# A change to a kernel

A Trainium2 kernel in raw Bass. Each change is traced through the code before it is run; then its result is given, and at the end why.

## The inputs

From the reference program:

~~~python
D_MODEL = 1024
BATCH = 1
SEQ = 512
DEPTH = 1
N_META = 16
EPS = 1e-6
DA_HEADS = 4
DA_HEAD_DIM = 64
DA_V_DIM = 2 * DA_HEAD_DIM
DA_WIDTH = DA_HEADS * DA_V_DIM
ROPE_THETA = 500000.0
ROPE_DIM = DA_HEAD_DIM // 4
Q_BLOCK = 128
GLA_HEADS = 4
GLA_DK = 64
GLA_DV = 128
GLA_WIDTH = GLA_HEADS * GLA_DV
GLA_GATE_RANK = 16
GLA_TAU = 16.0
GLA_CHUNK = 64
MIX_WIDTH = DA_WIDTH + GLA_WIDTH
IN_SIZES = (DA_HEADS * 2 * DA_HEAD_DIM, DA_HEADS * 2 * DA_HEAD_DIM, DA_WIDTH, GLA_HEADS * GLA_DK, GLA_HEADS * GLA_DK, GLA_WIDTH, GLA_WIDTH, GLA_GATE_RANK, GLA_GATE_RANK)
IN_WIDTH = sum(IN_SIZES)
PEER_HEADS = 8
PEER_NKEYS = 128
PEER_EXPERTS = PEER_NKEYS * PEER_NKEYS
PEER_KEY_DIM = 128
PEER_TOPK = 16
PEER_BLOCK = 256
POOL_WINDOWS = (2, 4, 8, 16)
N_POOL_GROUPS = 4
D_POOL = D_MODEL // 2
POOL_GROUP = D_POOL // N_POOL_GROUPS
N_HEADS = 8
D_LAT = D_MODEL // 8
N_IDX_HEADS = 8
D_IDX = 32
INDEX_SCALE = (N_IDX_HEADS ** -0.5) * (D_IDX ** -0.5)
ATTN_SCALE = D_LAT ** -0.5
def setup_inputs(seed=0):
    out = dict(first_inputs(seed))
    for name, value in second_inputs(seed + 1).items():
        if name != "x":
            out[name + "_2"] = value
    return out
def setup_inputs(seed=0):
    import zlib
    import numpy as np
    out = dict(_drawn_inputs(seed))
    spreads = {}
    factors = {'gla_norm_w': 2.697, 'b_gate_2': 8.0, 'kv_norm_g_2': 3.579}
    for name, (base, spread) in spreads.items():
        noise = np.random.default_rng([zlib.crc32(name.encode()), seed]).standard_normal(out[name].shape)
        drawn = base * np.exp(spread * noise) if base else spread * noise
        out[name] = jnp.asarray(drawn.astype(out[name].dtype))
    for name, factor in factors.items():
        out[name] = (out[name] * factor).astype(out[name].dtype)
    return out
~~~

## The kernel

This version passes the check below. Parts that the changes do not touch are left out, as marked.

~~~python
import collections
import itertools
import math
from contextlib import ExitStack
import numpy as np
import concourse.bass as bass
from concourse import mybir
F32 = mybir.dt.float32
F32R = mybir.dt.float32r
BF16 = mybir.dt.bfloat16
U32 = mybir.dt.uint32
ALU = mybir.AluOpType
ACT = mybir.ActivationFunctionType
AX = mybir.AxisListType
P = 128
D = 1024
KD = D // P
T = 512
NT = T // P
META = 16
TM = META + T
HM = TM // 2
BANK = 512
NBANK = 8
SLAB = 2
SLOTS = 4
# ... lines 27 to 29 left out
DA_HEADS, DA_DIM, DA_V = 4, 64, 128
# ... lines 31 to 36 left out
CONSTS = {}
# ... lines 38 to 81 left out
        self.eng, self.sem, self.n = eng, sem, 0
        self.turn, self.per_turn = None, 0
# ... lines 84 to 89 left out
        self.turn, self.per_turn, self.start = turn, per_turn, self.n
# ... lines 91 to 93 left out
        self.turn = None
SEMAPHORES = []
class Scope:
# ... lines 97 to 100 left out
    def sem(self, name):
        sem = self.nc.alloc_semaphore(f"{self.name}_{name}")
        SEMAPHORES.append(sem)
        return sem
    def block(self):
        return self.ctx.enter_context(self.nc.Block())
class WeightRing:
    def __init__(self, s, side="left"):
        self.raw = s.sb("w_raw", [P, SLOTS, SLAB, BANK], side=side)
        self.hi = s.sb("w_hi", [P, SLOTS, SLAB, BANK], F32R, side=side)
        self.lo = s.sb("w_lo", [P, SLOTS, SLAB, BANK], F32R, side=side)
        self.next = 0
        self.landed = [s.sem(f"w_landed{k}") for k in range(SLOTS)]
# ... lines 114 to 117 left out
    def open_raw(self, pool):
        pool.sem_inc(self.raw_free, SLOTS)
    def open_slots(self, pe):
        pe.sem_inc(self.slot_free, SLOTS - 1)
    def load(self, sp, n, slot, src, parts=None):
        sp.wait_ge(self.raw_free, n + 1)
        width = src.shape[2]
        sp.dma_start(self.raw[:, slot, :src.shape[1], :width], src).then_inc(self.landed[slot], 16)
    def round_hi(self, act, n, slot, turn, width=BANK, rows=SLAB):
# ... lines 127 to 137 left out
def split_products(pe, out, lhs, rhs, start, stop, skip=False, frees=None):
    first = pe.matmul(out, lhs[0], rhs[0], start=start, stop=False, skip_group_check=skip)
    if frees is not None:
        first.then_inc(frees, 1)
# ... lines 142 to 145 left out
AHEAD, REST = slice(0, SLOTS - 1), slice(SLOTS - 1, None)
class Gemm:
    def __init__(self, s, ring, bank, name="", banks=NBANK):
        self.ring, self.bank, self.banks = ring, bank, banks
        self.tile_done, self.bank_free = s.sem(name + "tile_done"), s.sem(name + "bank_free")
        self.slab0, self.tile0 = ring.next, 0
    def plan(self, blocks, turns=1):
# ... lines 153 to 181 left out
    def on_sync(self, sp, b, turn=0, part=slice(None)):
# ... lines 183 to 185 left out
    def on_scalar(self, act, b, turn=0, part=slice(None)):
        for i in range(b["slabs"])[part]:
            n = b["slab0"] + i
            self.ring.round_hi(act, n + turn * b["per"][0], n % SLOTS,
                               n // SLOTS + turn * (b["per"][0] // SLOTS), b["width"])
    def on_gpsimd(self, pool, b, turn=0, part=slice(None)):
# ... lines 192 to 194 left out
    def on_tensor(self, pe, b, turn=0, between=None, ready=None):
        ring = self.ring
        for i in range(b["slabs"]):
            n = b["slab0"] + i
            pe.wait_ge(ring.lo_ready, n + 1 + turn * b["per"][0])
            for kk in range(SLAB):
                kt = i * SLAB + kk
                if ready:
                    ready(kt)
                first, final = kt == 0, kt == b["ktiles"] - 1
                for j, m in enumerate(b["ms"]):
                    n_tile = b["tile0"] + j
                    if first:
                        pe.wait_ge(self.bank_free, n_tile + 1 + turn * b["per"][1])
                    frees = ring.slot_free if kk == 0 and j == 0 else None
                    out = self.bank[:, n_tile % self.banks, :]
                    wh, wl = ring.hi[:, n % SLOTS, kk, :], ring.lo[:, n % SLOTS, kk, :]
                    if b["kind"] == "rows":
                        w = (wh[:, 0:b["width"]], wl[:, 0:b["width"]])
                        last = split_products(pe, out[:, 0:b["width"]], b["x"](kt, m), w, first, final, frees=frees)
                    else:
                        c = slice(m[0] * P, (m[0] + 1) * P)
                        x = b["x"](kt, m[1])
                        last = split_products(pe, out[:, 0:x[0].shape[-1]], (wh[:, c], wl[:, c]), x, first, final,
                                              frees=frees)
                    if final:
                        last.then_inc(self.tile_done, 1)
            if between:
                between(i)
    def take(self, eng, b, use, turn=0):
# ... lines 225 to 228 left out
class RowStats:
# ... lines 230 to 239 left out
    def on_scalar(self, act, ready):
        for j in range(self.tiles + 1):
            if j < self.tiles:
                t = self.order[j]
                ready(act, t)
                if j:
                    act.wait_ge(self.squared, j)
                src, n = self.tile(t)
                act.activation(self.junk[0:n, :], src, ACT.Square, accum_out=self.ss[0:n, t:t + 1])\
                    .then_inc(self.squared, 1)
            if j:
                t = self.order[j - 1]
                n = self.tile(t)[1]
                act.wait_ge(self.meaned, j)
                act.activation(self.root[0:n, t:t + 1], self.ss[0:n, t:t + 1], ACT.Sqrt).then_inc(self.rooted, 1)
# ... lines 255 to 268 left out
class NormColumns:
    def __init__(self, s, rows, meta, gain_col, hi, lo, ident, bank, xs=None, junk=None,
                 gain_landed=None, turn=0, meta_first=False):
        self.turn, self.meta_first = turn, meta_first
        self.gain_landed = gain_landed
        self.stats = RowStats(s, rows, meta, junk=junk)
        self.meta, self.gain, self.hi, self.lo, self.ident, self.bank = meta, gain_col, hi, lo, ident, bank
        self.xs = s.sb("n_xs", [P, self.stats.tiles, D]) if xs is None else xs
        self.mtmp = s.sb("n_mtmp", [P, KD, META]) if meta is not None else None
        self.scaled, self.turned = s.sem("n_scaled"), s.sem("n_turned")
        self.hi_done, self.done = s.sem("n_hi"), s.sem("n_done")
# ... lines 280 to 284 left out
    def on_scalar(self, act, ready, between=None, after_1=None):
        self.stats.on_scalar(act, ready)
        if between:
            between()
        if self.gain_landed is not None:
            act.wait_ge(self.gain_landed, 16)
        for k in range(KD):
            act.wait_ge(self.turned, k + 1)
            act.activation(self.hi[:, k, self.cols], self.bank[:, (k + self.turn) % NBANK, :], ACT.Copy,
                           scale=self.gain[:, k:k + 1]).then_inc(self.hi_done, 1)
            if k == 1 and after_1:
                after_1()
    def on_vector(self, dve, chain, between=None):
        def scale(t):
            src, n = self.stats.tile(t)
# ... lines 300 to 309 left out
        for k in range(KD):
            dve.wait_ge(self.hi_done, k + 1)
            dve.scalar_tensor_tensor(self.lo[:, k, self.cols], self.bank[:, (k + self.turn) % NBANK, :], self.gain[:, k:k + 1],
                                     self.hi[:, k, self.cols].bitcast(F32), ALU.mult, ALU.subtract)\
                .then_inc(self.done, 1)
        if self.meta is not None and not self.meta_first:
            dve.wait_ge(self.turned, KD + 1)
            self.take_meta(dve, chain, 0).then_inc(self.done, 1)
    def take_meta(self, dve, chain, b):
        src = self.bank[:, b, 0:KD * META].rearrange("p (k m) -> p k m", k=KD)
        gain = self.gain[:, :].unsqueeze(2).to_broadcast([P, KD, META])
        chain(dve.tensor_tensor(self.mtmp[:, :, :], src, gain, ALU.mult))
        hi = self.hi[:, :, 0:META]
# ... lines 323 to 326 left out
    def on_tensor(self, pe):
        def turn_token(t, k):
            last = pe.transpose(self.bank[:, (k + self.turn) % NBANK, t * P:(t + 1) * P],
                                self.xs[:, t, k * P:(k + 1) * P], self.ident)
            if t == NT - 1:
                last.then_inc(self.turned, 1)
        def turn_meta(b):
            for k in range(KD):
                last = pe.transpose(self.bank[:, b, k * META:(k + 1) * META],
                                    self.xs[0:META, NT, k * P:(k + 1) * P], self.ident[0:META, 0:META])
            return last
        if self.meta_first:
            pe.wait_ge(self.scaled, 1)
            turn_meta(NBANK - 1).then_inc(self.meta_turned, 1)
        for t in range(NT):
            pe.wait_ge(self.scaled, t + 1 + self.meta_first)
            for k in range(KD - self.meta_first):
                turn_token(t, k)
        if self.meta_first:
            pe.wait_ge(self.meta_done, 1)
            for t in range(NT):
                turn_token(t, KD - 1)
        elif self.meta is not None:
            pe.wait_ge(self.scaled, NT + 1)
            pe.wait_ge(self.done, 1)
            turn_meta(0).then_inc(self.turned, 1)
def phase_project_1(nc, bank, const, io, life):
    with ExitStack() as ctx:
        s = Scope(nc, ctx, "p1")
        FW, BW = 0, 1
        GK = GLA_HEADS * GLA_DK
# ... lines 358 to 361 left out
        gemm = Gemm(s, ring, bank, banks=5)
# ... lines 363 to 366 left out
        km, kmT = s.sb("km", [P, 2, META]), w2_bias[0:META, 0:GK]
# ... lines 368 to 374 left out
        S = {n: s.sem(n) for n in names}
        ident = const[:, CONSTS["ident"][0]:CONSTS["ident"][1]]
# ... lines 377 to 400 left out
        def columns(kt, half):
            c = slice(half * HM, (half + 1) * HM)
            return xh[:, kt, c], xl[:, kt, c]
# ... lines 404 to 442 left out
        def _(act):
# ... lines 444 to 452 left out
            norm.on_scalar(act, lambda e, t: e.wait_ge(x_landed[t], 16),
                           lambda: gemm.on_scalar(act, blocks[0], 0, AHEAD))
            round_to(gv_b["slab0"])
            for i, (n, ts) in enumerate(groups):
                act.wait_ge(S["y_done"], i + 1)
                act.activation(e[0:n, ts, :], e[0:n, ts, :], ACT.Exp, scale=-1.0).then_inc(S["e_done"], 1)
# ... lines 459 to 471 left out
            act.activation(km[:, :, :], bank[:, SIDE, 64:64 + 2 * META].rearrange("p (m c) -> p m c", m=2), ACT.Exp,
                           scale=-1.0).then_inc(S["grown"], 1)
# ... lines 474 to 478 left out
            for g in range(4):
                act.wait_ge(S["k_turned"], g + 1)
                act.activation(ksT[:, g, :, :].rearrange("p t c -> p (t c)"), bank[:, SIDE + 1 + g % 2, :], ACT.Copy)\
                    .then_inc(S["k_taken"], 1)
            act.wait_ge(S["k_turned"], 5)
            act.activation(kmT[:, :], bank[0:META, SIDE + 1, 0:GK], ACT.Copy).then_inc(S["k_taken"], 1)
            act.wait_ge(S["decayed"], 1)
            for i in range(4):
                round_to(v_b["slab0"] + i + 2)
                if i == 0:
                    act.wait_ge(S["kv_done"], 1)
                    for m in range(2):
                        last = act.activation(st[:, m, 0, :], bank[:, SIDE, m * GLA_DV:(m + 1) * GLA_DV], ACT.Copy,
                                              scale=decay_m[:, m:m + 1])
                    last.then_inc(S["kv_taken"], 1)
                for n in (2 * i, 2 * i + 1):
                    d, cp, half = chunk_units[n]
                    act.wait_ge(S["kv_done"], n + 2)
                    for j in range(2):
                        for m in range(2):
# ... lines 499 to 502 left out
                            last = act.activation(st[:, g, to, :],
                                                  bank[:, SIDE + (n + 1) % 3, (j * 2 + m) * GLA_DV:(j * 2 + m + 1) * GLA_DV],
                                                  ACT.Copy, scale=decay[:, g, ch:ch + 1])
                    last.then_inc(S["kv_taken"], 1)
            round_to(gr_b["slab0"] + SLOTS - 1)
        @block.tensor
        def _(pe):
            ring.open_slots(pe)
            pe.wait_ge(c_landed, 16)
            norm.on_tensor(pe)
            gemm.on_tensor(pe, zT_b, ready=lambda kt: pe.wait_ge(norm.done, max(kt + 1, 2)))
            gemm.on_tensor(pe, gq_b)
            pe.wait_ge(S["w2_landed"], 16 * 4)
            pe.wait_ge(gemm.bank_free, gemm.freed(zT_b))
            for t, n in tiles:
                if t >= 2:
                    pe.wait_ge(S["y_taken"], t - 1)
                cols = slice(META + t * P, META + (t + 1) * P) if t < NT else slice(0, META)
                pe.matmul(bank[0:n, SIDE + 1 + t % 2, :], L["zT"][rows96, 0, cols], w2[rows96, :], start=True, stop=True)\
                    .then_inc(S["z_done"], 1)
            gemm.on_tensor(pe, gk_b)
            gemm.on_tensor(pe, gv_b)
# ... lines 525 to 544 left out
            gemm.on_tensor(pe, q_b)
            pe.wait_ge(S["grown"], 5)
            for g in range(4):
# ... lines 548 to 550 left out
                for t in range(NT):
                    last = pe.transpose(bank[:, SIDE + 1 + g % 2, t * P:(t + 1) * P], ks[:, g, t * P:(t + 1) * P], ident)
                last.then_inc(S["k_turned"], 1)
            pe.wait_ge(S["km_done"], 1)
            pe.wait_ge(S["k_taken"], 4)
            for m in range(2):
                last = pe.transpose(bank[0:META, SIDE + 1, m * P:(m + 1) * P], km[:, m, :], ident)
            last.then_inc(S["k_turned"], 1)
            def within_chunks(t):
# ... lines 560 to 563 left out
                for d in range(2):
                    for hd in range(GLA_HEADS):
                        g, hp = 2 * d + hd // 2, hd % 2
                        r = slice(hp * GLA_DK, (hp + 1) * GLA_DK)
                        cols = slice((2 * d + hd // 2) * P, (2 * d + hd // 2 + 1) * P)
# ... lines 569 to 571 left out
            gemm.on_tensor(pe, k_b, between=within_chunks)
            def meta_state():
                pe.wait_ge(S["mid_taken"], 1)
                pe.wait_ge(gemm.bank_free, gemm.freed(gv_b))
# ... lines 576 to 581 left out
            def chunk_state(n):
# ... lines 583 to 587 left out
                for i in range(2):
                    t = 2 * half + i
                    r = slice(cp * CHUNK, (cp + 1) * CHUNK)
# ... lines 591 to 602 left out
            gemm.on_tensor(pe, v_b, between=states_after)
            def outputs(u):
# ... lines 605 to 611 left out
                for m in range(2):
                    hd = 2 * m + hp
                    r = slice(hp * GLA_DK, (hp + 1) * GLA_DK)
                    cols = slice(m * GLA_DV, (m + 1) * GLA_DV)
# ... lines 616 to 618 left out
                    for cp in range(2):
                        ch = 2 * t + cp
                        out = bank[cp * CHUNK:(cp + 1) * CHUNK, b, cols]
                        toks = slice(ch * CHUNK, (ch + 1) * CHUNK)
# ... lines 623 to 632 left out
            gemm.on_tensor(pe, gr_b, between=outputs_after)
        @block.vector
        def _(dve):
            chain = Chain(dve, vec)
            gemm.open_banks(dve)
            dve.memset(w2[96:P, :], 0.0).then_inc(S["zeroed"], 1)
            norm.on_vector(dve, chain)
            def take(b):
# ... lines 641 to 646 left out
                gemm.take(dve, b, use)
            def rotate(x, t0, t1, n):
# ... lines 649 to 656 left out
                dve.tensor_tensor(x1, r[0], r[1], ALU.subtract)
# ... lines 658 to 672 left out
            for i, (n, ts) in enumerate(groups):
                dve.wait_ge(S["ln_done"], i + 1)
                dve.scalar_tensor_tensor(y[0:n, ts, :], y[0:n, ts, :], 0.0, e[0:n, ts, :], ALU.min, ALU.subtract)\
# ... lines 676 to 678 left out
            dve.wait_ge(gemm.bank_free, gemm.freed(gk_b))
            for g in range(4):
                m = g % 2
                dve.wait_ge(S["grown"], g + 1)
                dve.scalar_tensor_tensor(qs[:, g, :], L["gqk"][:, m, META:TM], GLA_DK ** -0.5, qs[:, g, :],
                                         ALU.mult, ALU.mult)
                dve.tensor_tensor(ks[:, g, :], L["gqk"][:, 2 + m, META:TM], ks[:, g, :], ALU.mult)\
# ... lines 686 to 699 left out
            dve.tensor_tensor(km[:, :, :], km[:, :, :], L["gqk"][:, 2:4, 0:META], ALU.mult).then_inc(S["km_done"], 1)
            take(q_b)
            dve.wait_ge(gemm.bank_free, gemm.freed(q_b))
# ... lines 703 to 716 left out
            dve.wait_ge(gemm.bank_free, gemm.freed(k_b))
# ... lines 718 to 744 left out
def phase_diff_attention(nc, bank, const, io, life):
    with ExitStack() as ctx:
        s = Scope(nc, ctx, "da")
        q, k, km, v, vm, mix, mix_g, gr = (life[n] for n in ("q", "k", "k_m", "v", "v_m", "mix", "mix_g", "gr"))
        qT = s.sb("qT", [P, DA_HEADS, T])
        kT = s.sb("kT", [P, DA_HEADS, TM])
        norm_w, sq = s.sb("norm_w", [P, GLA_DV]), s.sb("sq", [P, NT * GLA_HEADS, GLA_DV])
        ss, root = s.sb("ss", [P, NT * GLA_HEADS]), s.sb("root", [P, NT * GLA_HEADS])
        p = s.sb("p", [P, 2, 2, TM])
        a = s.sb("a", [P, 2, TM])
        aT = s.sb("aT", [P, 2, T])
        aTm = s.sb("aTm", [META, 2, P])
        nmax, total, inv = s.sb("nmax", [P, 4]), s.sb("total", [P, 4]), s.sb("inv", [P, 4])
        lam_in = s.sb("lam_in", [P, 4, DA_DIM])
# ... lines 759 to 767 stand in the diff
        vec = s.sem("vector_steps")
        ident = const[:, CONSTS["ident"][0]:CONSTS["ident"][1]]
        turns = [(hd, t) for hd in range(DA_HEADS) for t in range(NT)]
        def pair(r, c):
            return 2 * c
        def scores_of(r, c):
            return bank[:, pair(r, c):pair(r, c) + 2, :].rearrange("p b n -> p (b n)")[:, 0:TM]
        O_BANK, M_BANK, W_BANK = 4, 5, 6
        block = s.block()
        @block.sync
        def _(sp):
            for n, name in enumerate(("da_lambda_q1", "da_lambda_k1", "da_lambda_q2", "da_lambda_k2")):
                sp.dma_start(lam_in[:, n, :], io[name].to_broadcast([P, DA_DIM])).then_inc(in_landed, 16)
# ... lines 781 to 786 stand in the diff
            act.activation(gr[:, :, :], gr[:, :, :], ACT.Silu).then_inc(gated, 1)
            act.wait_ge(mean, 1)
            act.activation(root[:, :], ss[:, :], ACT.Sqrt).then_inc(rooted, 1)
            act.wait_ge(lam_done, 1)
            act.activation(lam[:, :], lam_sum[:, :], ACT.Exp).then_inc(lam_exp, 1)
            for r in range(len(turns) + 3):
                if r >= 3:
# ... lines 794 to 797 left out
                    act.activation(aTm[:, e % 2, :], bank[0:META, M_BANK, 0:P], ACT.Copy)
                    act.activation(aT[:, e % 2, :], bank[:, W_BANK + e % 2, :], ACT.Copy).then_inc(aT_ready, 1)
                if r < len(turns):
                    for c in range(2):
                        u = 2 * r + c
                        act.wait_ge(maxed, u + 1)
                        if r >= 2:
                            act.wait_ge(diffed, r - 1)
                        act.activation(p[:, r % 2, c, :], scores_of(r, c), ACT.Exp,
                                       bias=nmax[:, u % 4:u % 4 + 1], accum_out=total[:, u % 4:u % 4 + 1])\
# ... lines 808 to 828 stand in the diff
                    for c in range(2):
                        u = 2 * r + c
                        if r:
                            pe.wait_ge(exped, u - 1)
                        cc = slice(c * DA_DIM, (c + 1) * DA_DIM)
                        b = pair(r, c)
                        pe.matmul(bank[:, b, :], qT[cc, hd, t * P:(t + 1) * P], kT[cc, hd, 0:BANK],
                                  start=True, stop=True)
                        pe.matmul(bank[:, b + 1, 0:TM - BANK], qT[cc, hd, t * P:(t + 1) * P],
                                  kT[cc, hd, BANK:TM], start=True, stop=True).then_inc(scored, 1)
                if 2 <= r <= len(turns) + 1:
# ... lines 840 to 842 left out
                    pe.transpose(bank[0:META, M_BANK, 0:P], a[:, e % 2, 0:META], ident)
                    for kt in range(NT):
                        last = pe.transpose(bank[:, W_BANK + e % 2, kt * P:(kt + 1) * P],
                                            a[:, e % 2, META + kt * P:META + (kt + 1) * P], ident)
# ... lines 847 to 853 left out
                    o = bank[:, O_BANK, 0:DA_V]
                    pe.matmul(o, aTm[:, e % 2, :], vm[:, hd * DA_V:(hd + 1) * DA_V], start=True, stop=False)
                    for kt in range(NT):
                        last = pe.matmul(o, aT[:, e % 2, kt * P:(kt + 1) * P],
                                         v[:, kt, hd * DA_V:(hd + 1) * DA_V], start=False, stop=kt == NT - 1)
                    last.then_inc(o_done, 1)
# ... lines 860 to 865 stand in the diff
            dve.wait_ge(in_landed, 16 * 4)
            for n in range(2):
                chain(dve.tensor_tensor(lam_prod[:, n, :], lam_in[:, 2 * n, :], lam_in[:, 2 * n + 1, :], ALU.mult))
            dve.tensor_reduce(lam_sum[:, :], lam_prod[:, :, :], AX.X, ALU.add).then_inc(lam_done, 1)
            dve.wait_ge(lam_exp, 1)
            chain(dve.tensor_tensor(lam[:, 0:1], lam[:, 1:2], lam[:, 0:1], ALU.subtract))
            chain(dve.tensor_scalar(lam[:, 0:1], lam[:, 0:1], -LAM_INIT, None, ALU.add))
            def weigh_linear(r):
                n, t = r, r // GLA_HEADS
                o = mix_g[:, t, r % GLA_HEADS * GLA_DV:(r % GLA_HEADS + 1) * GLA_DV]
                last = dve.scalar_tensor_tensor(o, o, root[:, n:n + 1], norm_w[:, :], ALU.mult, ALU.mult)
# ... lines 877 to 893 stand in the diff
            chain(dve.reciprocal(root[:, :], root[:, :]))
            def take_output(e):
                hd, t = turns[e]
                dve.wait_ge(o_done, e + 1)
                dve.tensor_copy(mix[:, t, hd * DA_V:(hd + 1) * DA_V], bank[:, O_BANK, 0:DA_V])\
# ... lines 899 to 924 left out
                    weigh_linear(r)
class TurnColumns:
    def __init__(self, s, source, hi, lo, ident, bank, name="t_"):
        self.source, self.hi, self.lo, self.ident, self.bank = source, hi, lo, ident, bank
        self.turned, self.hi_done, self.done = s.sem(name + "turned"), s.sem(name + "hi"), s.sem(name + "done")
# ... lines 930 to 945 stand in the diff
def phase_mix_out(nc, bank, const, io, life):
    dead = list(SEMAPHORES)
    SEMAPHORES.clear()
    with ExitStack() as ctx:
        s = Scope(nc, ctx, "mo")
# ... lines 951 to 954 left out
        gemm = Gemm(s, ring, bank)
        x_landed = s.sem("x_landed")
        norm_w = s.sb("norm_w", [P, DA_V])
        sq = s.sb("sq", [P, NT * DA_HEADS, DA_V])
        ss, root = s.sb("ss", [P, NT * DA_HEADS]), s.sb("root", [P, NT * DA_HEADS])
        w_landed, squared, mean, rooted, weighed, vec = (
            s.sem("norm_w_landed"), s.sem("squared"), s.sem("mean"), s.sem("rooted"), s.sem("weighed"),
            s.sem("vector_steps"))
        ident = const[:, CONSTS["ident"][0]:CONSTS["ident"][1]]
        first, second = range(KD // 2), range(KD // 2, KD)
        HALF_K = KD // 2
        def source(k, t):
            rows, k = (mix_g, k) if k < HALF_K else (mix, k - HALF_K)
            return rows[:, t, k * P:(k + 1) * P]
        turn = TurnColumns(s, source, xh, xl, ident, bank)
        def part(c0):
            return dict(kind="rows", slab=lambda i, _: weight_slab(io["w_out"], (i + HALF_K // SLAB) % (KD // SLAB), c0),
                        width=BANK, ktiles=KD, x=lambda kt, m: (xh[:, kt, m * P:(m + 1) * P], xl[:, kt, m * P:(m + 1) * P]),
                        meta=False, c0=c0)
        blocks = gemm.plan([part(0), part(BANK)])
        block = s.block()
        @block.sync
        def _(sp):
            sp.dma_start(norm_w[:, :], io["da_subln_w"].to_broadcast([P, DA_V])).then_inc(w_landed, 16)
            for n, b in enumerate(blocks):
                gemm.on_sync(sp, b)
                if n == 0:
                    sp.dma_start(x_in[:, :, :], io["x"].rearrange("(t p) d -> p t d", p=P)).then_inc(x_landed, 16)
        @block.gpsimd
        def _(pool):
            ring.open_raw(pool)
            for b in blocks:
                gemm.on_gpsimd(pool, b)
# ... lines 988 to 1000 stand in the diff
        @block.tensor
# ... lines 1002 to 1014 stand in the diff
            chain = Chain(dve, vec)
            gemm.open_banks(dve)
            turn.on_vector(dve, first)
            dve.wait_ge(squared, 1)
            chain(dve.tensor_reduce(ss[:, :], sq[:, :, :], AX.X, ALU.add))
            dve.tensor_scalar(ss[:, :], ss[:, :], 1.0 / DA_V, EPS, ALU.mult, ALU.add).then_inc(mean, 1)
            dve.wait_ge(w_landed, 16)
# ... lines 1022 to 1024 left out
            for t in range(NT):
                for hd in range(DA_HEADS):
                    o = mix[:, t, hd * DA_V:(hd + 1) * DA_V]
                    n = t * DA_HEADS + hd
# ... lines 1029 to 1032 left out
            for b in blocks:
                gemm.take(dve, b, lambda j, m, got: dve.tensor_tensor(
                    h[:, m, b["c0"]:b["c0"] + BANK], got, x_in[:, m, b["c0"]:b["c0"] + BANK], ALU.add))
VALUE_BANKS = (0, 1, 2, 3, 6, 7)
RAW, RING = 4, 3
# ... lines 1038 to 1050 left out
def expert_stream():
    first = [("query", n) for n in range(8)] + [("up", n) for n in range(8)]
    second = [("query", n) for n in range(8, 12)] + [("up", n) for n in range(8, 16)]
    third = [("query", n) for n in range(12, HP)] + [("up", n) for n in range(16, PEER_KEYS)]
    return first + second + third + [("down", n) for n in range(PEER_KEYS)]
# ... lines 1056 to 1061 left out
def phase_peer(nc, bank, const, io, life):
    with ExitStack() as ctx:
# ... lines 1064 to 1077 left out
        ident = const[:, CONSTS["ident"][0]:CONSTS["ident"][1]]
# ... lines 1079 to 1090 left out
        with ExitStack() as first:
            f = Scope(nc, first, "pp")
            gain = f.sb("gain", [P, KD])
            keys = f.sb("keys", [P, HP, PEER_KEYS])
            qT = f.sb("qT", [P, 2, T])
# ... lines 1096 to 1106 left out
            norm = NormColumns(f, h, None, gain, xh, xl, ident, bank, gain_landed=gain_landed, turn=A_BANK)
# ... lines 1108 to 1114 left out
        names = ("keys_landed", "w_hi", "w_lo", "item_done", "taken", "scored", "score_taken", "vector_steps",
                 "sc_used", "shifted", "exped", "hot_done", "hot_used", "picked", "turned", "gpsimd_steps",
                 "hot_ready", "spread", "spread_taken", "gated", "h_hi", "h_lo", "rows_done",
                 "rows_added", "keys_ready", "blank", "zeroed", "scattered", "places_ready", "h_own_ready", "macs")
        S = {n: s.sem(n) for n in names}
# ... lines 1120 to 1123 left out
        w_landed = [s.sem(f"w_landed{k}") for k in range(RAW)]
# ... lines 1125 to 1138 left out
        def on_sync(sp):
            def load(i):
# ... lines 1141 to 1143 left out
                if kind == "query":
                    src = io["peer_w_q"].rearrange("(k p) n -> p k n", p=P)[:, :, n * P:(n + 1) * P]
                    dst = raw[:, i % RAW, :].rearrange("p (k j) -> p k j", k=KD)
                else:
                    src, dst = io["peer_u" if kind == "up" else "peer_v"][n, :, :], raw[:, i % RAW, :]
                sp.dma_start(dst, src).then_inc(w_landed[i % RAW], 16)
# ... lines 1150 to 1260 left out
        def on_scalar(act, ahead):
            def split_hi(i):
                act.wait_ge(w_landed[i % RAW], 16 * (i // RAW + 1))
                if i >= RING:
                    act.wait_ge(S["item_done"], i - RING + 1)
                act.activation(wh[:, i % RING, :], raw[:, i % RAW, :], ACT.Copy).then_inc(S["w_hi"], 1)
            def take_item(i):
                kind, n = stream[i]
                act.wait_ge(S["item_done"], i + 1)
                if kind == "query":
                    if n >= 2:
                        act.wait_ge(S["scored"], n - 1)
                    act.activation(qT[:, n % 2, :], bank[:, A_BANK + i % 2, :], ACT.Copy).then_inc(S["taken"], 1)
# ... lines 1274 to 1296 left out
            def split_hidden(n):
# ... lines 1298 to 1302 left out
                act.activation(hh[:, n % 4, :], a_in[:, n % 4, :], ACT.Copy).then_inc(S["h_hi"], 1)
# ... lines 1304 to 1320 left out
        def on_tensor(pe):
            def across(i):
# ... lines 1323 to 1326 left out
                for kt in range(KD):
                    c = slice(kt * P, (kt + 1) * P)
                    if i == 0:
                        pe.wait_ge(norm.done, kt + 1)
# ... lines 1331 to 1343 left out
            def turn_picks():
# ... lines 1345 to 1348 left out
                last.then_inc(S["turned"], 1)
# ... lines 1350 to 1382 left out
        def on_vector(dve, ahead, own, weigh):
            chain = Chain(dve, S["vector_steps"])
            made = itertools.count()
            def split_lo():
                i = next(made)
                dve.wait_ge(S["w_hi"], i + 1)
                dve.tensor_tensor(wl[:, i % RING, :], raw[:, i % RAW, :], wh[:, i % RING, :].bitcast(F32),
                                  ALU.subtract).then_inc(S["w_lo"], 1)
# ... lines 1391 to 1510 left out
            dve.wait_ge(S["turned"], 1)
# ... lines 1512 to 1543 left out
POOL_GROUPS, POOL_D = 4, 512
AH, LAT = 8, 128
IDX_H, IDX_D = 8, 32
# ... lines 1547 to 1571 left out
class SecondPlan:
    def __init__(self):
# ... lines 1574 to 1577 left out
        self.banks, self.before = {}, {}
        holder, turn = {}, 0
        for i, (kind, n) in enumerate(items):
            if kind in ROWS:
                half = n // (len([e for e in items if e[0] == kind]) // 2)
                first = 4 * (half if kind == "wo" else 1 - half)
# ... lines 1584 to 1607 left out
def phase_second(nc, bank, io, life):
    with ExitStack() as ctx:
# ... lines 1610 to 1613 left out
        def over(name, first, shape, dt=F32):
# ... lines 1615 to 1656 left out
        scale, conv_w = s.sb("scale", [P, POOL_GROUPS]), s.sb("conv_w", [P, 3, POOL_GROUPS])
# ... lines 1658 to 1673 left out
        S = {n: s.sem(n) for n in names}
        w_landed = [s.sem(f"w_landed{k}") for k in range(RAW)]
        taken_by = {"act": S["act_taken"], "dve": S["dve_taken"]}
        ident = const[:, CONSTS["ident"][0]:CONSTS["ident"][1]]
# ... lines 1678 to 1693 left out
        I_BANK, C_BANK, M_BANK = 4, 6, 7
# ... lines 1695 to 1713 left out
        def on_sync(sp):
            def tile_columns(w, c0, n):
                return w.rearrange("(k p) n -> p k n", p=P)[:, :, c0:c0 + n]
            def load(i):
# ... lines 1718 to 1721 left out
                if kind in ROWS:
                    w, per = (io["w_o"], 4) if kind == "wo" else (io["w_down"], KF // 2)
                    src = weight_slab(w, n % per, n // per * BANK)
                elif kind == "index":
                    src = tile_columns(io["w_index"], n * P, P)
                elif kind == "latent":
                    src = tile_columns(io["w_latent"], 0, LAT)
                elif kind == "weigh":
                    src = tile_columns(io["w_latent"], LAT, IDX_H)
                elif kind in PAIRS:
                    src = tile_columns(io["w_a" if kind == "ya" else "w_c"], 2 * n * P, 2 * P)
                elif kind == "yb":
                    src = tile_columns(io["w_b"], n * P, P)
                elif kind in ("silu", "up"):
                    src = tile_columns(io["w_gate_up"], n // 2 * BANK + (kind == "up") * 2 * P + n % 2 * P, P)
                else:
                    first = {"u": 0, "q": 512, "cb": 1960, "cc": 1960 + 512, "cu": 1960 + 1024, "gate": 3496}[kind]
                    src = tile_columns(w2, first + n * P, P)
                k = src.shape[1]
                sp.dma_start(raw[:, i % RAW, 0:width(i)].rearrange("p (k n) -> p k n", k=k), src)\
                    .then_inc(w_landed[i % RAW], 16)
# ... lines 1743 to 1768 left out
        def on_gpsimd(pool):
# ... lines 1770 to 1779 left out
            for g in range(POOL_GROUPS):
                src, lo = u[:, g, :], 0
                for j in range(g + 1):
# ... lines 1783 to 1785 left out
                    src = dst
# ... lines 1787 to 1802 left out
        def split_hi(act, i):
            act.wait_ge(w_landed[i % RAW], 16 * (i // RAW + 1))
# ... lines 1805 to 1811 left out
        def on_scalar(act):
            def take(i):
# ... lines 1814 to 1826 left out
                elif kind == "weigh":
                    act.activation(wiT[:, :], got[0:IDX_H, :], ACT.Copy).then_inc(S["act_taken"], 1)
                else:
# ... lines 1830 to 1834 left out
                    if len(banks) == 2:
                        act.activation(dst[:, 0:HM], got[:, 0:HM], ACT.Copy)
                        act.activation(dst[:, HM:TM], bank[:, banks[1], 0:HM], ACT.Copy).then_inc(S["act_taken"], 1)
                    else:
                        act.activation(dst, got, ACT.Copy).then_inc(S["act_taken"], 1)
            def relu(n):
# ... lines 1841 to 1844 left out
                first = I_BANK + 2 * (hd % 2)
                pair = bank[:, first:first + 2, :].rearrange("p b n -> p (b n)")
                act.activation(rel[:, n % 2, 0:seen(t)], pair[:, 0:seen(t)], ACT.Relu).then_inc(S["relued"], 1)
            def attend(n):
# ... lines 1849 to 1854 left out
                if 3 <= n <= NP + 2:
                    e = n - 3
                    t = pairs[e][0]
                    act.wait_ge(S["turned"], e + 1)
# ... lines 1859 to 1863 left out
                if n < NP:
                    t = pairs[n][0]
                    act.wait_ge(S["maxed"], n + 1)
                    if n >= 3:
                        act.wait_ge(S["turned"], n - 2)
# ... lines 1869 to 1902 left out
            for k in range(KD):
                act.wait_ge(S["x_turned"], k + 1)
                act.activation(xh[:, k, tokens], bank[:, k, :], ACT.Copy, scale=gain[:, k:k + 1]).then_inc(S["x_hi"], 1)
            act.wait_ge(S["small_landed"], 16 * 5)
            for i in range(N):
# ... lines 1908 to 1916 left out
                if i == at["q", 1]:
                    c_stats.on_scalar(act, lambda e, t: e.wait_ge(S["c_rows"], 1))
                if i == at["q", 4]:
                    act.wait_ge(S["c_back"], 1)
                    act.activation(cT[:, META:TM], bank[:, C_BANK, :], ACT.Copy)
                    act.activation(cT[:, 0:META], bank[:, M_BANK, 0:META], ACT.Copy).then_inc(S["c_ready"], 1)
# ... lines 1923 to 1928 left out
                if i == at["yb", 0]:
                    act.wait_ge(S["conv_done"], 1)
                    act.wait_ge(S["o_lo"], NP)
                    act.activation(vh[:, :, :], conv, ACT.Copy).then_inc(S["conv_hi"], 1)
                if kind == "yc":
                    for d in (2 * n, 2 * n + 1):
                        act.wait_ge(S["summed_c"], d + 1)
                        act.activation(mh[:, d, :], m_sum[:, d, :], ACT.Copy).then_inc(S["m_hi"], 1)
                if (kind, n) == ("wo", 7):
                    norm_2.on_scalar(act, lambda e, t: e.wait_ge(S["h_done"], t + 1))
                if kind == "up":
                    act.wait_ge(S["hidden"], n + 1)
                    act.activation(ah[:, n, :], hid[:, n % 2, :], ACT.Copy).then_inc(S["a_hi"], 1)
            last_stats.on_scalar(act, lambda e, t: e.wait_ge(S["h_done"], NT + t + 1))
        def on_tensor(pe):
            def across(i, after):
# ... lines 1945 to 1949 left out
                xs_h, xs_l, first = columns_of(kind)
# ... lines 1951 to 1969 left out
                else:
# ... lines 1971 to 1976 left out
                    for kt in range(KD):
# ... lines 1978 to 1982 left out
                        if (kind, n) == ("silu", 0):
                            pe.wait_ge(norm_2.done, kt + 1)
# ... lines 1985 to 2008 left out
            def attend(n):
# ... lines 2010 to 2026 left out
                if 2 <= n <= NP + 1:
# ... lines 2028 to 2036 left out
                    last.then_inc(S["turned"], 1)
# ... lines 2038 to 2057 left out
            for i in range(N):
# ... lines 2059 to 2087 left out
                if i == at["q", 3]:
# ... lines 2089 to 2091 left out
                    pe.transpose(bank[:, M_BANK, 0:META], cm[:, :], ident[0:META, 0:META]).then_inc(S["c_back"], 1)
# ... lines 2093 to 2100 left out
        def lower(dve, i):
            dve.wait_ge(S["w_hi"], i + 1)
            dve.tensor_tensor(wl[:, i % RING, 0:width(i)], raw[:, i % RAW, 0:width(i)],
                              wh[:, i % RING, 0:width(i)].bitcast(F32), ALU.subtract).then_inc(S["w_lo"], 1)
# ... lines 2105 to 2116 left out
        def on_vector(dve):
# ... lines 2118 to 2160 left out
            def attend(n):
                if n >= 4:
# ... lines 2163 to 2166 left out
                    dve.tensor_tensor(ol[:, hd, cols], bank[:, O_BANK, 0:P], oh[:, hd, cols].bitcast(F32),
                                      ALU.subtract).then_inc(S["o_lo"], 1)
# ... lines 2169 to 2251 left out
            for k in range(KD):
                dve.wait_ge(S["x_hi"], k + 1)
                dve.scalar_tensor_tensor(xl[:, k, tokens], bank[:, k, :], gain[:, k:k + 1],
                                         xh[:, k, tokens].bitcast(F32), ALU.mult, ALU.subtract).then_inc(S["x_done"], 1)
# ... lines 2256 to 2258 left out
            for i in range(N):
# ... lines 2260 to 2262 left out
                if i == 1:
                    dve.wait_ge(S["x_turned"], KD + 1)
                    src = bank[:, I_BANK, 0:KD * META].rearrange("p (k m) -> p k m", k=KD)
# ... lines 2266 to 2330 left out
        bank = whole.enter_context(nc.psum_tensor("bank", [P, NBANK, BANK], F32))
# ... lines 2332 to 2419 left out
def kernel(**inputs):
# ... lines 2421 to 2424 left out
    for name, a in layouts({n: np.asarray(a) for n, a in inputs.items()}).items():
        a = np.ascontiguousarray(a)
        arrays[f"in_{name}"] = a
        io[name] = nc.dram_tensor(f"in_{name}", a.shape, mybir.dt.from_np(a.dtype), kind="ExternalInput").ap()
    for name, shape in SCRATCH.items():
        io[name] = nc.dram_tensor(f"scratch_{name}", shape, F32, kind="Internal").ap()
    io["out"] = nc.dram_tensor("out", (T, D), F32, kind="ExternalOutput").ap()
# ... lines 2432 to 2434 left out
~~~

## The check

Each version is built for the chip and then run in the instruction-level simulator with its race detector on. The run must end, and the outputs must be finite and agree with the reference within bounds. A version can fail by a data race, a semaphore race, a deadlock, NaN or inf, wrong values, a read of memory that it has not written, or a refusal by the build. The simulator fills memory that was never written with NaN and refuses most reads of bytes that still belong to an earlier tile.

## Change 1, to the kernel above

~~~diff
--- before.py
+++ after.py
@@ -759,9 +759,10 @@
         lam_prod = s.sb("lam_prod", [P, 2, DA_DIM])
         lam_sum, lam = s.sb("lam_sum", [P, 2]), s.sb("lam", [P, 2])
         in_landed = s.sem("in_landed")
-        cols_ready, w_landed = s.sem("cols_ready"), s.sem("norm_w_landed")
+        q_ready, k_ready, w_landed = s.sem("q_ready"), s.sem("k_ready"), s.sem("norm_w_landed")
         squared, mean, rooted, gated = s.sem("squared"), s.sem("mean"), s.sem("rooted"), s.sem("gated")
-        tp, lam_exp, lam_done = s.sem("transposed"), s.sem("lam_exp"), s.sem("lam_done")
+        q_turned, k_turned = s.sem("q_turned"), s.sem("k_turned")
+        lam_exp, lam_done = s.sem("lam_exp"), s.sem("lam_done")
         scored, maxed, exped, pair_done = s.sem("scored"), s.sem("maxed"), s.sem("exped"), s.sem("pair_done")
         diffed, a_turned, aT_ready = s.sem("diffed"), s.sem("a_turned"), s.sem("aT_ready")
         o_done, o_taken = s.sem("o_done"), s.sem("o_taken")
@@ -781,6 +782,9 @@
             sp.dma_start(norm_w[:, :], io["gla_norm_w"].to_broadcast([P, GLA_DV])).then_inc(w_landed, 16)
         @block.scalar
         def _(act):
+            for hd in range(DA_HEADS):
+                act.wait_ge(q_turned, hd + 1)
+                act.activation(qT[:, hd, :], bank[:, hd, :], ACT.Copy, scale=DA_DIM ** -0.5).then_inc(q_ready, 1)
             act.activation(sq[:, :, :].rearrange("p (t h) v -> p t h v", t=NT),
                            mix_g[:, :, :].rearrange("p t (h v) -> p t h v", h=GLA_HEADS), ACT.Square)\
                 .then_inc(squared, 1)
@@ -808,21 +812,20 @@
                             .then_inc(exped, 1)
         @block.tensor
         def _(pe):
-            def columns(n, src):
-                if n >= 4:
-                    pe.wait_ge(cols_ready, n - 3)
+            def columns(b, hd, src, turned):
                 for t in range(NT):
-                    last = pe.transpose(bank[:, n % 4, t * P:(t + 1) * P], src(t), ident)
-                last.then_inc(tp, 1)
+                    last = pe.transpose(bank[:, b, t * P:(t + 1) * P], src[:, t, hd * P:(hd + 1) * P], ident)
+                last.then_inc(turned, 1)
             for hd in range(DA_HEADS):
-                columns(hd, lambda t: q[:, t, hd * P:(hd + 1) * P])
+                columns(hd, hd, q, q_turned)
+                columns(DA_HEADS + hd, hd, k, k_turned)
+            pe.wait_ge(q_ready, 1)
             for hd in range(DA_HEADS):
-                columns(DA_HEADS + hd, lambda t: k[:, t, hd * P:(hd + 1) * P])
-            for hd in range(DA_HEADS):
-                last = pe.transpose(bank[:, 4, hd * META:(hd + 1) * META], km[:, hd * P:(hd + 1) * P],
+                last = pe.transpose(bank[:, 0, hd * META:(hd + 1) * META], km[:, hd * P:(hd + 1) * P],
                                     ident[0:META, 0:META])
-            last.then_inc(tp, 1)
-            pe.wait_ge(cols_ready, 2 * DA_HEADS + 1)
+            last.then_inc(k_turned, 1)
+            pe.wait_ge(q_ready, DA_HEADS)
+            pe.wait_ge(k_ready, DA_HEADS + 1)
             for r in range(len(turns) + 3):
                 if r < len(turns):
                     hd, t = turns[r]
@@ -860,6 +863,13 @@
         @block.vector
         def _(dve):
             chain = Chain(dve, vec)
+            for hd in range(DA_HEADS):
+                dve.wait_ge(k_turned, hd + 1)
+                dve.tensor_copy(kT[:, hd, META:TM], bank[:, DA_HEADS + hd, :]).then_inc(k_ready, 1)
+            dve.wait_ge(k_turned, DA_HEADS + 1)
+            dve.tensor_copy(kT[:, :, 0:META],
+                            bank[:, 0, 0:DA_HEADS * META].rearrange("p (h m) -> p h m", m=META))\
+                .then_inc(k_ready, 1)
             dve.wait_ge(squared, 1)
             chain(dve.tensor_reduce(ss[:, :], sq[:, :, :], AX.X, ALU.add))
             dve.tensor_scalar(ss[:, :], ss[:, :], 1.0 / GLA_DV, EPS, ALU.mult, ALU.add).then_inc(mean, 1)
@@ -877,17 +887,6 @@
                 if r % GLA_HEADS == GLA_HEADS - 1:
                     chain(last)
                     dve.tensor_tensor(mix_g[:, t, :], mix_g[:, t, :], gr[:, t, :], ALU.mult)
-            for hd in range(DA_HEADS):
-                dve.wait_ge(tp, hd + 1)
-                dve.tensor_scalar(qT[:, hd, :], bank[:, hd % 4, :], DA_DIM ** -0.5, None, ALU.mult)\
-                    .then_inc(cols_ready, 1)
-            for hd in range(DA_HEADS):
-                dve.wait_ge(tp, DA_HEADS + hd + 1)
-                dve.tensor_copy(kT[:, hd, META:TM], bank[:, hd % 4, :]).then_inc(cols_ready, 1)
-            dve.wait_ge(tp, 2 * DA_HEADS + 1)
-            dve.tensor_copy(kT[:, :, 0:META],
-                            bank[:, 4, 0:DA_HEADS * META].rearrange("p (h m) -> p h m", m=META))\
-                .then_inc(cols_ready, 1)
             dve.wait_ge(w_landed, 16)
             dve.wait_ge(rooted, 1)
             dve.wait_ge(gated, 1)
@@ -930,16 +929,16 @@
     def on_tensor(self, pe, ks):
         for k in ks:
             for t in range(NT):
-                last = pe.transpose(self.bank[:, k, t * P:(t + 1) * P], self.source(k, t), self.ident)
+                last = pe.transpose(self.bank[:, 4 + k % 4, t * P:(t + 1) * P], self.source(k, t), self.ident)
             last.then_inc(self.turned, 1)
     def on_scalar(self, act, ks):
         for k in ks:
             act.wait_ge(self.turned, k + 1)
-            act.activation(self.hi[:, k, :], self.bank[:, k, :], ACT.Copy).then_inc(self.hi_done, 1)
+            act.activation(self.hi[:, k, :], self.bank[:, 4 + k % 4, :], ACT.Copy).then_inc(self.hi_done, 1)
     def on_vector(self, dve, ks):
         for k in ks:
             dve.wait_ge(self.hi_done, k + 1)
-            dve.tensor_tensor(self.lo[:, k, :], self.bank[:, k, :], self.hi[:, k, :].bitcast(F32), ALU.subtract)\
+            dve.tensor_tensor(self.lo[:, k, :], self.bank[:, 4 + k % 4, :], self.hi[:, k, :].bitcast(F32), ALU.subtract)\
                 .then_inc(self.done, 1)
 PEER_H, PEER_KEYS, PEER_K = 8, 128, 16
 HP = 2 * PEER_H
@@ -988,13 +987,14 @@
             nc.clear_and_free_semaphores(dead)
         @block.scalar
         def _(act):
+            turn.on_scalar(act, first)
             act.activation(sq[:, :, :].rearrange("p (t h) v -> p t h v", t=NT),
                            mix[:, :, :].rearrange("p t (h v) -> p t h v", h=DA_HEADS), ACT.Square)\
                 .then_inc(squared, 1)
-            turn.on_scalar(act, first)
+            gemm.on_scalar(act, blocks[0], 0, slice(0, 1))
             act.wait_ge(mean, 1)
             act.activation(root[:, :], ss[:, :], ACT.Sqrt).then_inc(rooted, 1)
-            gemm.on_scalar(act, blocks[0], 0, AHEAD)
+            gemm.on_scalar(act, blocks[0], 0, slice(1, SLOTS - 1))
             turn.on_scalar(act, second)
             gemm.on_scalar(act, blocks[0], 0, REST)
             gemm.on_scalar(act, blocks[1])
@@ -1002,13 +1002,15 @@
         def _(pe):
             ring.open_slots(pe)
             turn.on_tensor(pe, first)
-            pe.wait_ge(turn.done, HALF_K)
+            def turned(kt):
+                if kt < HALF_K:
+                    pe.wait_ge(turn.done, kt + 1)
             def turn_rest(i):
                 if i == 1:
                     pe.wait_ge(weighed, 1)
                     turn.on_tensor(pe, second)
                     pe.wait_ge(turn.done, KD)
-            gemm.on_tensor(pe, blocks[0], between=turn_rest)
+            gemm.on_tensor(pe, blocks[0], between=turn_rest, ready=turned)
             gemm.on_tensor(pe, blocks[1])
         @block.vector
         def _(dve):
~~~

### Trace

1. Hunks in order.
 - Semaphores: `cols_ready` and `tp` go; `q_ready`, `k_ready`, `q_turned`, `k_turned` come.
 - Scalar in attention: four new copies from banks 0..3 into `qT` with scale 0.125.
 - Tensor in attention: q goes to banks 0..3, k to banks 4..7, the meta keys to bank 0.
 - Vector in attention: kT copies move to the front and read banks 4..7 and bank 0; the old block goes, qT scaling included.
 - `TurnColumns`: bank `k` becomes `4 + k % 4`.
 - `phase_mix_out` scalar: the first turn precedes the square; slab 0 is rounded before `mean`, slabs 1 and 2 after the root.
 - `phase_mix_out` tensor: the single wait for `HALF_K` becomes `ready=turned`, one wait per k tile.

2. Attention, the first transposes. The loop gives bank 0 q0, bank 4 k0, bank 1 q1, bank 5 k1, up to bank 3 q3 and bank 7 k3. Eight distinct banks, so no wait is needed among these eight writes. The fourth transpose of each group carries the increment. The Trainium skill's PSUM page says matmuls complete in program order, so the last one's increment covers the three before it. `q_turned` ends at 4, `k_turned` at 4 before the meta turn. Each bank is exactly 512 columns: t=3 writes 384..511.

3. Does the Scalar engine read a bank that another engine touches? For hd=0 it waits `q_turned` 1 and reads bank 0; PE by then writes bank 4 or later. hd=3 reads bank 3 after `q_turned` 4. The vector copies read banks 4..7 after `k_turned` hd+1. The only reused bank in this stage is 0: `pe.wait_ge(q_ready, 1)` stands before the meta transposes, and `q_ready` 1 is attached to the activation that reads bank 0. It cannot be met by another increment, since only the Scalar engine raises `q_ready`, in order. Bank 0 is ordered.

4. Meta keys. Four transposes write columns hd*16..hd*16+15 of bank 0, 64 in all; `k_turned` becomes 5. Vector waits `k_turned, DA_HEADS + 1` = 5 and reads columns 0..63, viewed as (4, 16) per partition, into `kT[:, :, 0:META]` of shape [128, 4, 16]. Same shape on both sides. `k_ready` reaches 5 with this copy.

5. Scores then reuse banks 0..3 (`pair` returns 0 or 2, plus one). PE waits `q_ready` 4, so the Scalar reads of banks 0..3 are done and `qT` is fully written; it waits `k_ready` 5, so the meta read of bank 0 and all kT writes are done. Output, meta and weight banks 4, 5, 6 and 7 were read by kT copies 1..4, also covered by `k_ready` 5. On the first turn r=0 no `exped` wait stands, and none is needed for these banks.

6. Is there a cycle? Scalar waits q turns, which PE issues with no wait. PE waits `q_ready` 1, from Scalar's first instruction. Vector waits `k_turned` 5, which follows. Scalar then squares and raises `squared`, runs Silu, and waits `mean`; Vector has passed the kT copies and computes `mean`. Then `lam_done`, `lam_exp` and `rooted` follow in the old order. Vector's remaining waits `w_landed`, `rooted`, `gated` are all raised earlier without PE. No loop closes.

7. Values of qT. Formerly `tensor_scalar` by `DA_DIM ** -0.5`; now a Copy activation with the same scale. That factor is 2^-3, so the fp32 product is exact, and the ScalarE page gives the affine as one fused multiply-add. Source is fp32 PSUM, destination `qT` is allocated with no dtype given beside other working fp32 tiles. Operands are legal on both engines: Scalar and Vector may read PSUM and write SBUF.

8. Do the removed names linger? Printed lines hold no use of `tp` or `cols_ready` after the change. The left-out stretches at 794, 840, 847 and 899 are unseen; the printed ones around them use `aT_ready`, `o_done` and `diffed`. Two more semaphores are allocated than before; the total is not printed.

9. `phase_mix_out`, banks. `first` is k=0..3, banks 4..7; `second` is k=4..7, again banks 4..7. Block 0 is rows with four tiles; with 8 banks its tiles 0..3 take banks 0..3 and block 1's tiles 4..7 take banks 4..7 (the planning lines are left out, but `n_tile % self.banks` is printed and the product covers four row tiles per half). Question: can the second turn overwrite bank 4 while Scalar or Vector still reads k=0? `turn_rest` runs after slab i=1. Before it, `ready(kt)` ran for kt=0,1,2,3, the last being `pe.wait_ge(turn.done, 4)`. `done` 4 is Vector's read of bank 7, which itself waited `hi_done` 4 from Scalar. All readers of banks 4..7 are finished.

10. Can the early matmuls collide? At kt=0 PE waits `done` 1 and writes banks 0..3, while Scalar and Vector may still read banks 5..7. Different banks, so no conflict; under the old bank choice this would have clashed, and the shift to 4..7 removes it. The data: `xh[:, 0]` and `xl[:, 0]` are written before `done` 1. For kt=4..7 `turned` does nothing, but `turn_rest` at i=1 ended with `pe.wait_ge(turn.done, KD)`. Slab 2 starts at kt=4, after that. Block 1 writes banks 4..7 after `done` 8, so the second turn's reads are over too.

11. Scalar order in mix-out. The first turn waits `turned` 1..4, which PE issues first. Square then reads `mix`, and Vector scales `mix` only after `squared`, so no overwrite precedes it. `round_hi` for slab 0 needs a landed weight; `sp` loads it with `raw_free` opened by the pool. Slabs 1 and 2 come from `slice(1, SLOTS - 1)`, REST is slab 3: together 0..3, each once, in order.

12. Deadlock here? PE needs slabs 0 and 1 before `turn_rest`; slab 1's rounding waits behind `mean`. `mean` comes from Vector after the first turn and `squared`, neither of which depends on PE's products. `weighed` needs `rooted`, issued before slab 1. Then Scalar waits `turned` 5..8, raised after `weighed`. Slab 3 follows the second turn and PE wants it only after `done` 8. Slot tokens: three opened, slab 0's first product adds the fourth before slab 3 is rounded; the body of `round_hi` is left out. It closes.

13. Other users of the shifted `TurnColumns`: only `turn` in `phase_mix_out` is printed; the peer phase uses `NormColumns`. Phase starts now write banks 5..7 earlier in attention than before, but attention and `phase_mix_out` each have their own block and use all banks already; how a block's end orders engines is not printed.

14. Weighing: no fault found. The riskiest new access is the meta transposes into bank 0 while Scalar drains q, closed by `pe.wait_ge(q_ready, 1)`; next is the second turn into banks 4..7, closed by `pe.wait_ge(turn.done, kt + 1)` at kt=3. What remains is unseen lines. The forecast is that the check will be met.

Verdict before the run: it passes the check (chance of passing: 90 in 100).

### Result

The version passed the check. It also gave the right result on a Trainium2 chip.

## Why change 1 passed

A near version failed with a data race:

~~~text
PsumBankConflict: PSUM bank conflict (core 0): PE WRITE(bank) and the earlier DVE READ(bank) both use PSUM bank 1, partitions 0-31, and nothing orders them: the earlier instruction is DVE instruction #299 and engine PE is only synchronized with DVE instructions through #298.
Prior Instruction I-3165 : DVE TensorTensor wait:S[mo_t_hi]>=2 out=[dt.float32r@mo_xl_set+512:[[4096, 128], [1, 512]]] in=[dt.float32@bank_set+512:[[4096, 128], [1, 512]], dt.float32@mo_xh_set+512:[[4096, 128], [1, 512]]] op=AluOpType.subtract  update:S[mo_t_done]++1
[cut]
~~~

From that version to this one:

~~~diff
--- before.py
+++ after.py
@@ -930,14 +930,14 @@
         for k in ks:
             for t in range(NT):
-                last = pe.transpose(self.bank[:, k, t * P:(t + 1) * P], self.source(k, t), self.ident)
+                last = pe.transpose(self.bank[:, 4 + k % 4, t * P:(t + 1) * P], self.source(k, t), self.ident)
             last.then_inc(self.turned, 1)
     def on_scalar(self, act, ks):
         for k in ks:
             act.wait_ge(self.turned, k + 1)
-            act.activation(self.hi[:, k, :], self.bank[:, k, :], ACT.Copy).then_inc(self.hi_done, 1)
+            act.activation(self.hi[:, k, :], self.bank[:, 4 + k % 4, :], ACT.Copy).then_inc(self.hi_done, 1)
     def on_vector(self, dve, ks):
         for k in ks:
             dve.wait_ge(self.hi_done, k + 1)
-            dve.tensor_tensor(self.lo[:, k, :], self.bank[:, k, :], self.hi[:, k, :].bitcast(F32), ALU.subtract)\
+            dve.tensor_tensor(self.lo[:, k, :], self.bank[:, 4 + k % 4, :], self.hi[:, k, :].bitcast(F32), ALU.subtract)\
                 .then_inc(self.done, 1)
 PEER_H, PEER_KEYS, PEER_K = 8, 128, 16
~~~

The most fragile place is the loosened wait in `phase_mix_out`. The single `pe.wait_ge(turn.done, HALF_K)` became `pe.wait_ge(turn.done, kt + 1)` per k tile, so the first product starts once Vector has finished k=0 only. Its four row tiles go to `self.bank[:, n_tile % self.banks, :]`, banks 0..3 (likely, as `plan` is left out), while Scalar and Vector may still read the turned columns k=1..3.

`4 + k % 4` keeps those columns in banks 4..7, so the two sets are disjoint. The near version kept `self.bank[:, k, :]`. Its message shows the Vector subtract of k=1 (`mo_t_hi` >= 2, `bank_set+512`, bank 1) against a PE write of bank 1, with PE synchronized only through the instruction before it. The PE instruction is not named; likely it is the first product's second row tile at kt=0.

The rule, from the PSUM page and the message: accesses by two engines to one bank and quadrant must be ordered by a semaphore.

Reuse of banks 4..7 by the second turn is held by the kt=3 wait, `done` 4, which PE passes before `turn_rest(1)`. In attention, bank 0 is reused only after `pe.wait_ge(q_ready, 1)`.

The trace in hindsight. Step 10 decided it: it named the clash "under the old bank choice", which the near version's message confirms; step 9 closed the second turn. One incomplete detail, in step 13: "Phase starts now write banks 5..7 earlier in attention than before". There bank 4 is also new at the start: k0 now goes to bank 4, where formerly the meta keys were the first to go, after all eight turns. So it is banks 4..7. Step 6 is false in saying that `rooted` and `gated` are raised without PE: Scalar now raises both after its four `q_turned` waits, and `rooted` also follows Vector's wait for `k_turned` 5. No loop forms, since PE's turns wait only for `q_ready` 1. Steps 9, 10 and 12 rested partly on left-out lines: the tile numbering in `plan`, the body of `round_hi`, and where `weighed` is raised. The pass and the chip's right result settle the doubt over phase boundaries and slot tokens for this version.

To carry over. When one wait for a whole group of PSUM readers is split into a wait per tile, check that the banks the consumer's matmuls write are disjoint from the banks whose readers are not yet waited for.
